# A change to a kernel

A Trainium2 kernel in raw Bass. Each change is traced through the code before it is run; then its result is given, and at the end why.

## The inputs

From the reference program:

~~~python
D_MODEL = 1024
BATCH = 1
SEQ = 256
DEPTH = 1
RET_HEADS = 4
RET_QK_DIM = 128
RET_V_DIM = 256
RET_CHUNK = 128
RET_QK_W = RET_HEADS * RET_QK_DIM
RET_V_W = RET_HEADS * RET_V_DIM
NA_HEADS = 8
NA_HEAD_DIM = 64
NA_W = NA_HEADS * NA_HEAD_DIM
GRID_W = 64
NA_WIN_ROWS = 8
NA_WIN_COLS = 16
NA_Q_BLOCK_COLS = 16
NA_K_BLOCK_COLS = 32
NA_REL_ROWS = 2 * NA_WIN_ROWS - 1
NA_REL_COLS = 2 * NA_WIN_COLS - 1
D_FF = 2816
RMS_EPS = 1e-6
ROPE_BASE = 10000.0
NEG_INF = -1e30
MIX_SPLITS = (RET_QK_W, RET_QK_W, RET_V_W, RET_V_W, NA_W, NA_W, NA_W, D_MODEL, D_MODEL)
MIX_IN_W = sum(MIX_SPLITS)
DEPTH_2 = 2
N_MIXERS = 2
N_MOBA_LAYERS = (DEPTH_2 + 1) // 2
N_DIFF_LAYERS = DEPTH_2 // 2
MOBA_HEAD_DIM = 64
MOBA_HEADS = D_MODEL // MOBA_HEAD_DIM
MOBA_BLOCK = 256
MOBA_TOPK = 3
MOBA_Q_CHUNK = 16
DIFF_HEAD_DIM = 64
DIFF_HEADS = D_MODEL // (2 * DIFF_HEAD_DIM)
DIFF_Q_BLOCK = 128
D_FF_2 = 4 * D_MODEL
ROPE_THETA = 500000.0
MOBA_ROT = MOBA_HEAD_DIM // 4
LN_EPS = 1e-5
def setup_inputs(seed=0):
    out = dict(first_inputs(seed))
    for name, value in second_inputs(seed + 1).items():
        if name != "x":
            out[name + "_2"] = value
    return out
def setup_inputs(seed=0):
    import zlib
    import numpy as np
    out = dict(_drawn_inputs(seed))
    spreads = {}
    factors = {'na_rel_bias': 8.0,
     'ffn2_post_norm': 3.357,
     'diff_lam_q1_2': 5.783,
     'diff_lam_k1_2': 4.168,
     'diff_lam_k2_2': 3.695,
     'diff_subln_g_2': 8.0}
    for name, (base, spread) in spreads.items():
        noise = np.random.default_rng([zlib.crc32(name.encode()), seed]).standard_normal(out[name].shape)
        drawn = base * np.exp(spread * noise) if base else spread * noise
        out[name] = __import__('jax').numpy.asarray(drawn.astype(out[name].dtype))
    for name, factor in factors.items():
        out[name] = (out[name] * factor).astype(out[name].dtype)
    return out
~~~

## The kernel

This version passes the check below. Parts that the changes do not touch are left out, as marked.

~~~python
from contextlib import ExitStack
from dataclasses import dataclass
from typing import Any
import math
import numpy as np
import concourse.bass as bass
from concourse import mybir
ALU = mybir.AluOpType
ACT = mybir.ActivationFunctionType
AX = mybir.AxisListType
F32 = mybir.dt.float32
F32R = mybir.dt.float32r
U32 = mybir.dt.uint32
I32 = mybir.dt.int32
P = 128
SEQ = 256
NT = SEQ // P
D = 1024
KD = D // P
BANK = 512
D_FF = 2816
FF_B = 256
N_FF = D_FF // FF_B
D_MLP = 4096
MLP_B = 512
N_MLP = D_MLP // MLP_B
UNIT = 2048
RING = 4
AHEAD = 3
RET_H, RET_DK, RET_DV = 4, 128, 256
NA_H, NA_D = 8, 64
GRID = 64
REL_R, REL_C = 15, 31
GRID_R = SEQ // GRID
REL_USED = 2 * GRID_R - 1
ROT = 8
HD = 64
RMS_EPS, LN_EPS, SUBLN_EPS = 1e-6, 1e-5, 1e-5
# ... lines 39 to 45 left out
N_MIX = len(MIX_BLOCKS)
QKV_BLOCKS = [("q", 0), ("k", 0), ("v", 0), ("q", 1), ("k", 1), ("v", 1)]
QKV_COL = {"q": 0, "k": D, "v": 2 * D}
U_FFN1 = 0
U_MIX = U_FFN1 + 3 * N_FF
U_FFN2 = U_MIX + 2 * N_MIX + 2 + 4 + 4
U_MOBA = U_FFN2 + 3 * N_FF
U_MLP1 = U_MOBA + 2 * len(QKV_BLOCKS) + 4
U_DIFF = U_MLP1 + 4 * N_MLP
U_MLP2 = U_DIFF + 2 * len(QKV_BLOCKS) + 4
# ... lines 56 to 61 left out
S_FFN1, S_MIX, S_FFN2, S_MOBA, S_MLP1, S_DIFF, S_MLP2 = range(7)
LAST_UNIT = {S_FFN1: U_MIX - 1, S_MIX: U_FFN2 - 1, S_FFN2: U_MOBA - 1, S_MOBA: U_MLP1 - 1, S_MLP1: U_DIFF - 1,
             S_DIFF: U_MLP2 - 1, S_MLP2: N_UNITS - 1}
CH_START = 0
CH_MIX = 8
CH_NA, CH_RET, CH_MERGED = 16, 20, 28
CH_FFN2, CH_MOBA = 36, 44
CH_MOBA_O, CH_MLP1, CH_DIFF, CH_DIFF_O, CH_MLP2 = 52, 60, 68, 76, 84
# ... lines 70 to 76 stand in the diff
             (None, ["O6", "W7"]), (None, ["O7"]), (None, ["T1"]), (14, []), (15, [])]
N_PIECE = 24
LOOP_STEPS = 4
@dataclass
class Count:
    base: int
    per: int = 0
    turn: Any = None
    def __add__(self, n):
        return Count(self.base + n, self.per, self.turn)
    def value(self, scale=1, plus=0):
        v = self.base * scale + plus
        return v if self.turn is None else self.turn * (self.per * scale) + v
    def slot(self, ring=RING):
        assert self.turn is None or self.per % ring == 0
        return self.base % ring
class Steps:
    def __init__(self, sem):
        self.sem, self.n = sem, 0
    def inc(self, ins):
        ins.then_inc(self.sem, 1)
        self.n += 1
    def wait(self, eng):
        eng.wait_ge(self.sem, self.n)
def two_blocks_kernel(nc, d, out):
    with ExitStack() as ctx:
        def sb(name, shape, dt=F32):
            return ctx.enter_context(nc.sbuf_tensor(name, shape, dt))
        def sem(name):
            return ctx.enter_context(nc.semaphore(name))
# ... lines 107 to 110 left out
        xT_hi = sb("xT_hi", [P, KD, SEQ], F32R)
        xT_lo = sb("xT_lo", [P, KD, SEQ], F32R)
# ... lines 113 to 117 left out
        ident = sb("ident", [P, P])
        ones = sb("ones", [P, P])
        vec_cols = sb("vec_cols", [P, 96])
        adab_cols = sb("adab_cols", [P, 96])
        mod_cols = sb("mod_cols", [P, 96])
        c_act = sb("c_act", [P, KD])
# ... lines 124 to 129 left out
        lam_prod = sb("lam_prod", [P, HD])
        subln = sb("subln", [P, P])
        na_mask = sb("na_mask", [P, GRID])
        sq = sb("sq", [P, NT])
# ... lines 134 to 143 stand in the diff
        bst = sb("bst", [P, NT, 2, 6])
        rel_dram = nc.dram_tensor("rel_scratch", (REL_USED * NA_H, GRID * P), F32, kind="Internal").ap()
        mod_dram = nc.dram_tensor("mod_scratch", (96, P), F32, kind="Internal").ap()
        ps = ctx.enter_context(nc.psum_tensor("ps", [P, 8 * BANK], F32))
        def bank(b, n=1):
            return ps[:, b * BANK:(b + n) * BANK]
        def part(off, n, t=None):
# ... lines 151 to 154 left out
        zt = part(2048, NT * D, NT)
# ... lines 156 to 167 left out
        bias = [part(10240, 512, NT), part(10752, 512, NT)]
# ... lines 169 to 176 left out
        o2 = part(8192, 2048, NT)
# ... lines 178 to 183 left out
        vec_rows, adab_rows = area[0:96, 0:P], area[0:96, P:2 * P]
        rel = area[0:REL_USED * NA_H, 11264 - P:11264]
        mod_rows = piece_acc[0:96, 0, 0:P]
        row_a, row_g, row_b = (aux[:, i * D:(i + 1) * D] for i in range(3))
# ... lines 188 to 193 left out
        w_landed = [sem(f"w_landed{i}") for i in range(RING)]
        w_hi, w_lo, w_used = sem("w_hi"), sem("w_lo"), sem("w_used")
        act_done, hid_done = sem("act_done"), sem("hid_done")
# ... lines 197 to 203 stand in the diff
        xsq_done, rstd_x_done = sem("xsq_done"), sem("rstd_x_done")
        proj_out = sem("proj_out")
        rot_done, headT, headT_out = sem("rot_done"), sem("headT"), sem("headT_out")
        mod_landed = [sem("mod_landed0"), sem("mod_landed1")]
# ... lines 208 to 214 stand in the diff
        exponent_done, decay_done = sem("exponent_done"), sem("decay_done")
        ret_s, ret_p, ret_y, ret_sq, ret_out = (sem("ret_" + n) for n in ("scores", "probs", "sums", "squares", "out"))
        gate_rg, gated, half_merged, merged = sem("gate_rg"), sem("gated"), sem("half_merged"), sem("merged")
        rel_zero, rel_in, rel_out, bias_in, bias_done = (
            sem(n) for n in ("rel_zero", "rel_in", "rel_out", "bias_in", "bias_done"))
        at_s, at_m, at_e, at_w, at_t, at_p, at_sq, at_o, at_out = (
            sem("at_" + n) for n in ("scores", "max", "exp", "weights", "weightsT", "weightsT_out", "squares",
                                     "outputs", "outputs_out"))
        mod_fin, mod_T, mod_row, mod_st = sem("mod_fin"), sem("mod_T"), sem("mod_row"), sem("mod_st")
        x_fin, stored = sem("x_fin"), sem("stored")
        block = ctx.enter_context(nc.Block())
        def chunk_off(s, k):
            if s in (S_FFN1, S_FFN2, S_MLP1):
                return (6, 0)[k // 4] * BANK + (k % 4) * SEQ
            return k * SEQ
        @block.sync
        def _(sp):
            def slot_free(u):
                if u.turn is not None or u.base >= RING:
                    sp.wait_ge(w_lo, u.value(1, 1 - RING))
            def unit(u, src, k):
                slot_free(u)
                dst = w_raw[:, u.slot(), :].rearrange("p (k n) -> p k n", k=k)
                sp.dma_start(dst, src).then_inc(w_landed[u.slot()], 32)
            def swiglu_in(u, w, i, half):
                slot_free(u)
                dst = w_raw[:, u.slot(), :].rearrange("p (k g f) -> p k g f", k=4, g=2)
                for g in range(2):
                    src = w[:, 4 * half:4 * half + 4, g, bass.ds(i.value(FF_B), FF_B)]
                    sp.dma_start(dst[:, :, g, :], src).then_inc(w_landed[u.slot()], 16)
            def swiglu(u0, w_in, w_out):
                w_in = w_in.rearrange("(k p) (g f) -> p k g f", p=P, g=2)
                w_out = w_out.rearrange("(b k p) n -> p b k n", p=P, k=2)
                def out_unit(u, i):
                    slot_free(u)
                    dst = w_raw[:, u.slot(), :].rearrange("p (k n) -> p k n", k=2)
                    src = w_out[:, bass.ds(i.value(), 1), :, :].rearrange("p b k n -> p (b k) n")
                    sp.dma_start(dst, src).then_inc(w_landed[u.slot()], 32)
# ... lines 253 to 264 left out
            def mlp(u0, layer):
# ... lines 266 to 269 left out
                def down(u, i, half):
                    src = w_dn[:, bass.ds(i.value(2, half), 1), :, :].rearrange("p b k n -> p (b k) n")
# ... lines 272 to 287 left out
            def qkv_out(u0, w_in, w_out):
                w_in = w_in.rearrange("(k p) n -> p k n", p=P)
                w_out = w_out.rearrange("(k p) n -> p k n", p=P)
                for b, (name, j) in enumerate(QKV_BLOCKS):
                    for half in range(2):
# ... lines 293 to 298 stand in the diff
                for half in range(2):
                    square(U_MIX + 2 * b + half, w_mix, MIX_COLS[name] // BANK + j, half)
            u = U_MIX + 2 * N_MIX
# ... lines 302 to 316 left out
            for t in range(NT):
                sp.wait_ge(x_fin, t + 1)
                sp.dma_start(out[0, t * P:(t + 1) * P, :], x[:, t, :]).then_inc(stored, 16)
            sp.wait_ge(stored, 16 * NT)
        @block.tensor
        def _(pe):
# ... lines 323 to 341 left out
            def down_unit(u, c0, first, last, tile0=False):
# ... lines 343 to 345 left out
                for t in range(NT):
                    tok = slice(t * P, (t + 1) * P)
                    for n in range(2):
                        col = slice(n * BANK, (n + 1) * BANK)
# ... lines 350 to 355 left out
            def transposes(src, col0, n, off0):
                for c in range(n):
                    for t in range(NT):
                        off = off0 + c * SEQ + t * P
                        mm = pe.transpose(ps[:, off:off + P], src[:, t, col0 + c * P:col0 + (c + 1) * P], ident[:, :])
                return mm
# ... lines 362 to 368 stand in the diff
                        if t == NT - 1:
                            mm.then_inc(chunksT, 1)
            def chunks_of(src, col0, n, off0):
                for c in range(n):
                    transposes(src, col0 + c * P, 1, off0 + c * SEQ).then_inc(chunksT, 1)
# ... lines 374 to 379 left out
            def piece_columns(p, i, col):
                pe.wait_ge(mod_step, p.value(KD, KD))
# ... lines 382 to 388 left out
            def swiglu(u0, b0, p0, ch):
# ... lines 390 to 417 left out
                pe.wait_ge(piece_out, p0 + N_FF + 1)
# ... lines 419 to 442 left out
            def proj(u0, pb, b, half, ch):
                if b >= 2 and half == 0:
                    pe.wait_ge(proj_out, pb + b - 1)
                pair = 4 + 2 * (b % 2)
                in_unit(Count(u0 + 2 * b + half), xT, 4 * half, [pair, pair + 1], half == 0, half == 1,
# ... lines 448 to 454 stand in the diff
            pe.wait_ge(ones_set, 1)
            swiglu(U_FFN1, B_FFN1, 0, CH_START)
# ... lines 457 to 550 left out
            pe.wait_ge(ch_lo, CH_RET + KD)
# ... lines 552 to 569 left out
            pe.transpose(ps[0:96, 4 * BANK:4 * BANK + P], mod_cols[:, :], ident[:, :]).then_inc(mod_T, 1)
            x_chunks(S_FFN2, x)
            pe.wait_ge(mod_row, 1)
            def attention(u0, pb, hb, ab, ch, ch_o, diff):
# ... lines 574 to 627 left out
                for slot, events in ATTENTION:
                    if slot is not None and slot < 12:
                        proj(u0, pb, slot // 2, slot % 2, ch)
                    elif slot is not None:
                        half, n = (slot - 12) // 2, (slot - 12) % 2
                        if slot == 12:
                            pe.wait_ge(proj_out, pb + 6)
                            pe.wait_ge(ch_lo, ch_o + 4)
# ... lines 636 to 647 left out
        def _(act):
            def split_hi(u):
                if u.turn is None and u.base >= N_UNITS:
                    return
                act.wait_ge(w_landed[u.slot()], u_landed(u))
                if u.turn is not None or u.base >= RING:
                    act.wait_ge(w_used, u.value(1, 1 - RING))
                act.activation(hi_w[:, u.slot(), :], w_raw[:, u.slot(), :], ACT.Copy).then_inc(w_hi, 1)
# ... lines 656 to 658 left out
            def chunk_his(first, n, off, dst, dst0, scale=None):
                for k in range(n):
                    act.wait_ge(chunksT, first + (k | 1) + 1)
                    src = ps[:, off(k):off(k) + SEQ]
                    act.activation(dst[:, dst0 + k, :], src, ACT.Copy,
                                   scale=1.0 if scale is None else scale[:, k:k + 1]).then_inc(ch_act, 1)
            def chunk_affine(s, j):
                first = CH_AFTER[s]
                for k in range(KD):
                    act.wait_ge(chunksT, first + (k | 1) + 1)
                    if k >= 2:
                        act.wait_ge(ch_lo, first + k - 1)
# ... lines 671 to 676 stand in the diff
                        act.wait_ge(tile0_done, s + 1)
                    else:
                        act.wait_ge(w_used, LAST_UNIT[s] + 1)
                    act.activation(zt[:, t, :], bank(base + 2 * t, 2), ACT.Square,
                                   accum_out=sq[:, t:t + 1]).then_inc(sq_done, 1)
# ... lines 682 to 688 stand in the diff
                def activation(b, i):
                    act.wait_ge(w_used, unit_of(b, i))
                    if b.turn is not None or i >= 1:
                        act.wait_ge(hid_done, b.value())
                    for t in range(NT):
                        pair = 4 + 2 * (i % 2)
                        ins = act.activation(act_s[:, t, 0:FF_B], ps[:, (pair + t) * BANK:(pair + t) * BANK + FF_B],
                                             ACT.Silu, scale=rstd_x[:, t:t + 1])
                    ins.then_inc(act_done, 1)
# ... lines 698 to 724 left out
            def mlp(u0, b0):
# ... lines 726 to 728 left out
                def activation(b, i):
                    act.wait_ge(w_used, units(b, i, 2 if i == 0 else 0))
                    if b.turn is not None or i >= 1:
                        act.wait_ge(hid_done, b.value())
                    pair = 4 + 2 * (i % 2)
                    act.activation(act_s, bank(pair, 2).rearrange("p (t n) -> p t n", t=NT), ACT.Relu)\
                       .then_inc(act_done, 1)
# ... lines 736 to 754 left out
                for i in range(N_MLP - 3, N_MLP - 1):
                    step(Count(u0 + 2 + 4 * i), Count(b0 + i), i)
# ... lines 757 to 775 stand in the diff
            x_squares(S_FFN1, 2)
            def mix_out(b):
                name, j = MIX_BLOCKS[b]
                act.wait_ge(w_used, U_MIX + 2 * b + 2)
# ... lines 780 to 790 left out
                col = slice(j * BANK, (j + 1) * BANK)
                for t in range(NT):
                    dst = {"rq": stage[0][:, t, :], "rk": stage[1][:, t, :], "nq": stage[0][:, t, :],
# ... lines 794 to 798 left out
            for slot in range(2 * N_MIX):
# ... lines 800 to 807 left out
                if 0 <= slot - 11 < RET_H:
# ... lines 809 to 813 left out
                    for t in range(NT):
                        off = (2 + h % 2) * BANK + t * RET_DV
                        ins = act.activation(squares_of[:, t, :], ps[:, off:off + RET_DV], ACT.Square,
                                             accum_out=head_sq[:, h % 2, t:t + 1])
# ... lines 818 to 851 left out
            act.activation(mod_rows[:, :], ps[0:96, 4 * BANK:4 * BANK + P], ACT.Copy).then_inc(mod_row, 1)
            chunk_affine(S_FFN2, 0)
            def attention(u0, pb, hb, ab, ch_o, diff):
                def project_out(b):
# ... lines 856 to 860 left out
                    for t in range(NT):
                        dst = v2[:, t, j * BANK:(j + 1) * BANK] if name == "v" else stage2[n % 2][:, t, :]
                        ins = act.activation(dst, bank(4 + 2 * (b % 2) + t), ACT.Copy)
                    ins.then_inc(proj_out, 1)
                def weights_out(c):
# ... lines 866 to 868 left out
                    act.activation(probsT[:, 0:n], ps[:, 2 * BANK:2 * BANK + n], ACT.Copy).then_inc(at_p, 1)
                def exps(c):
# ... lines 871 to 875 left out
                    for e in range(2):
                        for t in range(NT):
                            pr = probs[:, e * 3 * P:e * 3 * P + P] if t == 0 else probs[:, e * 3 * P + P:(e + 1) * 3 * P]
                            ins = act.activation(pr, pr, ACT.Exp, bias=top[:, e, t:t + 1],
                                                 accum_out=total[:, c % 2, 2 * e + t:2 * e + t + 1])
                    ins.then_inc(at_e, 1)
                def squares(c):
                    act.wait_ge(at_o, ab + c + 1)
                    act.wait_ge(at_sq, c)
                    act.wait_ge(at_out, ab + c)
# ... lines 886 to 895 stand in the diff
                        if event[0] == "W":
                            weights_out(int(event[1:]))
                    for event in before:
                        if event[0] == "S":
                            exps(int(event[1:]))
# ... lines 901 to 918 stand in the diff
        def _(vec):
            steps = Steps(vec_step)
            def then(ins):
                steps.inc(ins)
                steps.wait(vec)
            def split_lo(u):
                if u.turn is None and u.base >= N_UNITS:
                    return
                vec.wait_ge(w_hi, u.value(1, 1))
                vec.tensor_tensor(lo_w[:, u.slot(), :], w_raw[:, u.slot(), :], hi_w[:, u.slot(), :].bitcast(F32),
                                  ALU.subtract).then_inc(w_lo, 1)
            def chunk_los(first, n, off, hi, lo, dst0, scale=None):
                for k in range(n):
                    vec.wait_ge(ch_act, first + (k | 1) + 1)
                    src = ps[:, off(k):off(k) + SEQ]
                    h = hi[:, dst0 + k, :].bitcast(F32)
                    if scale is None:
                        ins = vec.tensor_tensor(lo[:, dst0 + k, :], src, h, ALU.subtract)
                    else:
                        ins = vec.scalar_tensor_tensor(out=lo[:, dst0 + k, :], in0=src, scalar=scale[:, k:k + 1],
                                                       in1=h, op0=ALU.mult, op1=ALU.subtract)
                    ins.then_inc(ch_lo, 1)
# ... lines 941 to 947 left out
            def rsqrt(dst, src, n, scale, eps):
                v, i, y, h = (newton[:, j, 0:n] for j in range(4))
                then(vec.tensor_scalar(v, src, scale, eps, ALU.mult, ALU.add))
                then(vec.tensor_scalar(i.bitcast(U32), v.bitcast(U32), 1, None, ALU.logical_shift_right))
                then(vec.tensor_scalar(y.bitcast(I32), i.bitcast(I32), -1.0, float(0x5F3759DF), ALU.mult, ALU.add))
                for step in range(3):
                    then(vec.tensor_tensor(h, y, y, ALU.mult))
                    then(vec.scalar_tensor_tensor(out=h, in0=h, scalar=-0.5, in1=v, op0=ALU.mult, op1=ALU.mult))
                    then(vec.scalar_tensor_tensor(out=dst if step == 2 else y, in0=h, scalar=1.5, in1=y,
                                                  op0=ALU.add, op1=ALU.mult))
            def x_factor(n):
                vec.wait_ge(xsq_done, NT * n)
                rsqrt(rstd_x[:, :], sq_x[:, :], NT, 1.0 / D, RMS_EPS)
                vec.engine_nop().then_inc(rstd_x_done, 1)
            def rms_update(s, n, base, row, weight):
                vec.wait_ge(sq_done, NT * (n + 1))
                rsqrt(rstd[:, :], sq[:, :], NT, 1.0 / D, RMS_EPS)
                vec.wait_ge(ld_row, 16 * (n + 1))
                for t in range(NT):
# ... lines 967 to 973 stand in the diff
                        vec.wait_ge(tile0_done, s + 1)
                        vec.wait_ge(ld_row, 16 * 3 * (n + 2))
# ... lines 976 to 979 left out
                    z = zt[:, t, :]
                    then(vec.tensor_tensor(z, bank(base + 2 * t, 2), row_a, ALU.mult))
                    then(vec.scalar_tensor_tensor(out=z, in0=x[:, t, :], scalar=ALPHA, in1=z, op0=ALU.mult, op1=ALU.add))
                    for c in range(2):
# ... lines 984 to 997 stand in the diff
                vec.tensor_tensor(hT_lo[:, 0:chunks, :], src.rearrange("p (c n) -> p c n", c=chunks),
                                  hT_hi[:, 0:chunks, :].bitcast(F32), ALU.subtract).then_inc(hidT_lo, 1)
            def piece_half(p, half):
# ... lines 1001 to 1005 left out
                for k in range(4):
# ... lines 1007 to 1010 left out
                    else:
                        vec.wait_ge(mod_step, p.value(KD, c))
# ... lines 1013 to 1015 left out
            def piece_result(p, i, col, more=0):
                vec.wait_ge(piece_cols, p.value(1, 1 + more))
                off = (5 + 2 * (i % 2)) * BANK + col
                vec.tensor_tensor(mod_cols[:, bass.ds(p.value(4), 4)], ps[:, off:off + 4],
                                  adab_cols[:, bass.ds(p.value(4), 4)], ALU.add).then_inc(piece_out, 1)
            def swiglu(u0, b0, p0):
# ... lines 1022 to 1052 left out
                with vec.Fori(0, (N_FF - 3) // LOOP_STEPS) as turn:
                    for j in range(LOOP_STEPS):
# ... lines 1055 to 1061 stand in the diff
                    if b.turn is not None or i >= 1:
                        vec.wait_ge(hidT, b.value())
# ... lines 1064 to 1075 left out
                with vec.Fori(0, (N_MLP - 4) // 2) as turn:
                    for j in range(2):
                        step(Count(u0 + 6 + 4 * j, 8, turn), Count(b0 + 1 + j, 2, turn), 1 + j)
# ... lines 1079 to 1086 stand in the diff
            for i in range(2):
                then(vec.tensor_tensor(lam_prod[:, :], lam_in[:, 2 * i, :], lam_in[:, 2 * i + 1, :], ALU.mult))
                ins = vec.tensor_reduce(lam[:, i:i + 1], lam_prod[:, :], AX.X, ALU.add)
# ... lines 1090 to 1102 stand in the diff
            then(vec.reciprocal(tmp, tmp))
            then(vec.tensor_tensor(s, z, tmp, ALU.mult))
# ... lines 1105 to 1111 left out
            then(vec.tensor_tensor(lam[:, 0:1], lam[:, 3:4], lam[:, 2:3], ALU.subtract))
            then(vec.tensor_scalar(lam[:, 0:1], lam[:, 0:1], -LAMBDA_INIT, None, ALU.add))
            then(vec.tensor_scalar(subln[:, :], subln[:, :], 1.0 - LAMBDA_INIT, None, ALU.mult))
            vec.wait_ge(c_done, 1)
# ... lines 1116 to 1121 stand in the diff
                if 0 <= slot - 15 < NA_H:
                    h = slot - 15
# ... lines 1124 to 1166 left out
                if slot in (5, 6, 10, 11):
# ... lines 1168 to 1171 left out
                    vec.scalar_tensor_tensor(out=decays[h % 2], in0=relu_t[1], scalar=decay[:, RET_H + h:RET_H + h + 1],
                                             in1=decay_tmp, op0=ALU.mult, op1=ALU.add).then_inc(exponent_done, 1)
# ... lines 1174 to 1180 stand in the diff
                                                head_rstd[:, t:t + 1], None, ALU.mult)
                    ins.then_inc(ret_out, 1)
                if slot in (16, 18):
# ... lines 1184 to 1186 left out
                    col = slice(j * BANK, (j + 1) * BANK)
                    vec.tensor_tensor(y_nat[:, :, col], y_nat[:, :, col], silu_rg[j], ALU.mult).then_inc(gated, 1)
                if 0 <= slot - 17 < NA_H:
# ... lines 1190 to 1192 left out
                    src = ps[:, 3 * BANK:3 * BANK + NT * NA_D].rearrange("p (t n) -> p t n", t=NT)
# ... lines 1194 to 1220 left out
            chunk_los(CH_MERGED, 4, lambda k: 6 * BANK + k * SEQ, hT_hi, hT_lo, 0)
            split_lo(Count(u + 5 + AHEAD))
            merge(1)
            split_lo(Count(u + 6 + AHEAD))
# ... lines 1225 to 1233 stand in the diff
            mods = mod_cols[:, :].rearrange("p (l g k) -> p l g k", l=2, g=6)
            for g in (1, 4):
                then(vec.tensor_scalar(mods[:, :, g:g + 2, :], mods[:, :, g:g + 2, :], 1.0, None, ALU.add))
# ... lines 1237 to 1240 left out
            for j in range(1, 4):
                layer, g = (0, 3) if j == 1 else (1, 3 * (j - 2))
                vec.tensor_tensor(aff_a[:, j, :], ln_g[:, j - 1, :], mods[:, layer, g + 1, :], ALU.mult)
                then(vec.tensor_tensor(aff_b[:, j, :], ln_b[:, j - 1, :], mods[:, layer, g + 1, :], ALU.mult))
                ins = vec.tensor_tensor(aff_b[:, j, :], aff_b[:, j, :], mods[:, layer, g, :], ALU.add)
# ... lines 1246 to 1251 stand in the diff
                    vec.wait_ge(proj_out, pb + 3 * (n // 2) + n % 2 + 1)
                    if n == 0:
                        vec.wait_ge(ld_tab, 16 * 5)
# ... lines 1255 to 1264 left out
                    vec.tensor_tensor(b, tm[2], tm[3], ALU.add).then_inc(rot_done, 1)
                def heads_out(n):
# ... lines 1267 to 1269 left out
                    dst = [q2T[0], k2T[0], q2T[1], k2T[1]][n]
                    vec.tensor_copy(dst, bank(0, 2).rearrange("p (c n) -> p c n", c=4)).then_inc(headT_out, 1)
                def scores(c):
# ... lines 1273 to 1276 left out
                    src = bank(0, 2).rearrange("p (e n) -> p e n", e=2)[:, :, 0:3 * P]
                    dst = probs.rearrange("p (e n) -> p e n", e=2)
# ... lines 1279 to 1284 left out
                def combine(c):
# ... lines 1286 to 1293 left out
                    for t in range(NT):
                        second = probs[:, 3 * P:6 * P][:, tiles[t]]
                        ins = vec.scalar_tensor_tensor(out=probs_w[:, tiles[t]], in0=second, scalar=inv[:, 2 + t:3 + t],
                                                       in1=probs_w[:, tiles[t]], op0=ALU.mult, op1=ALU.add)
                    ins.then_inc(at_w, 1)
                def outputs(c):
# ... lines 1300 to 1311 stand in the diff
                            vec.wait_ge(at_p, ab + c + 2)
                        then(vec.reciprocal(inv[:, :], total[:, c % 2, :]))
                        factor = inv[:, :].rearrange("p (e t) -> p e t", e=2).unsqueeze(3).broadcast_to([P, 2, NT, HD])
                        ins = vec.tensor_tensor(
                            o2[:, :, c * P:(c + 1) * P].rearrange("p t (e n) -> p e t n", e=2),
                            ps[:, off:off + 4 * HD].rearrange("p (e t n) -> p e t n", e=2, t=NT), factor, ALU.mult)
                    ins.then_inc(at_out, 1)
# ... lines 1319 to 1324 stand in the diff
                        n = int(event[1:])
                        if event[0] == "O":
# ... lines 1327 to 1352 stand in the diff
        def _(pool):
            pool.memset(ones[:, :], 1.0).then_inc(ones_set, 1)
# ... lines 1355 to 1365 stand in the diff
                const(lam_in[:, i, :], d[name].to_broadcast([P, HD]))
            const(subln[:, :], d["diff_subln_g_2"].to_broadcast([P, P]))
            const(na_mask[:, :], d["na_mask"])
            def row(dst, src):
                pool.dma_start(dst, src.to_broadcast([P, D])).then_inc(ld_row, 16)
            def modulation(layer):
                w = d["ada_w_2"][layer].rearrange("(k p) n -> p k n", p=P)
                p0 = layer * (N_PIECE // 2)
                def piece(p, i):
                    for half in range(2):
                        if p.turn is not None or p.base >= 1:
                            pool.wait_ge(mod_step, p.value(KD, 4 * half + 4 - KD))
                        dst = aux[:, half * UNIT:(half + 1) * UNIT].rearrange("p (k n) -> p k n", k=4)
                        src = w[:, 4 * half:4 * half + 4, bass.ds(i.value(BANK), BANK)]
                        pool.dma_start(dst, src).then_inc(mod_landed[half], 16)
# ... lines 1381 to 1391 left out
            pool.dma_start(rel_dram.rearrange("r (q c) -> r q c", c=P),
                           rel.unsqueeze(1).broadcast_to([REL_USED * NA_H, GRID, P])).then_inc(rel_out, 16)
            pool.wait_ge(rel_out, 16)
            def bias_of(h):
                if h >= 2:
                    pool.wait_ge(at_m, h - 1)
                for r in range(GRID_R):
                    src = bass.AP(tensor=rel_dram.tensor, offset=(h * REL_USED + GRID_R - 1 - r) * GRID * P + GRID - 1,
                                  ap=[[P - 1, GRID], [GRID * P, GRID_R], [1, GRID]])
                    rows = slice((r % 2) * GRID, (r % 2 + 1) * GRID)
                    dst = bias[h % 2][rows, r // 2, :].rearrange("p (k c) -> p k c", c=GRID)
                    pool.dma_start(dst, src).then_inc(bias_in, 16)
# ... lines 1404 to 1407 left out
            pool.wait_ge(mod_step, KD * N_PIECE // 2)
            row(row_a, d["mix_post_norm"])
            for i in range(2):
                pool.dma_start(relu_t[i], d["relu_t"][i]).then_inc(ld_tab, 16)
# ... lines 1412 to 1421 stand in the diff
            pool.dma_start(mod_dram, mod_rows[:, :]).then_inc(mod_st, 16)
            pool.wait_ge(mod_st, 16)
            for n, s in enumerate((S_MOBA, S_MLP1, S_DIFF, S_MLP2)):
                layer, j = n // 2, n % 2
                r0 = 48 * layer + 24 * j + 16
                row(row_a, mod_dram[r0:r0 + KD, :].rearrange("k p -> (k p)").unsqueeze(0))
                row(row_g, d["ln_g_2"][layer, j:j + 1, :])
                row(row_b, d["ln_b_2"][layer, j:j + 1, :])
# ... lines 1430 to 1436 stand in the diff
                    pool.tensor_tensor(x[:, t, :], x[:, t, :], row_b, ALU.add).then_inc(x_new, 1)
                pool.wait_ge(x_new, NT * (n + 1))
# ... lines 1439 to 1472 left out
~~~

## The check

Each version is built for the chip and then run in the instruction-level simulator with its race detector on. The run must end, and the outputs must be finite and agree with the reference within bounds. A version can fail by a data race, a semaphore race, a deadlock, NaN or inf, wrong values, a read of memory that it has not written, or a refusal by the build. The simulator fills memory that was never written with NaN and refuses most reads of bytes that still belong to an earlier tile. The race detector takes semaphore waits and drains, with what follows from them, as order. Queue order serves between TensorE's matmuls and transposes, except in the row-tile case below; on another engine it does not order a compute instruction's write after an earlier compute instruction's read, whatever the distance. It also counts as data races, when nothing orders them, two engines on one PSUM bank and 32-partition quadrant, reads included; two matmuls from different row tiles of one tiling mode into one bank and quadrant; and two Pool instructions in which different Q7 cores both read or both write the same 16 partitions, the cores being counted from each operand's start partition. A wait on an engine's compute instruction covers its earlier compute instructions. Most reads of SBUF or PSUM bytes last written under another tensor's name are refused, padding included.

## Change 1, to the kernel above

~~~diff
--- before.py
+++ after.py
@@ -70,7 +70,8 @@
 CH_AFTER = {-1: CH_START, S_FFN1: CH_MIX, S_MIX: CH_FFN2, S_FFN2: CH_MOBA, S_MOBA: CH_MLP1, S_MLP1: CH_DIFF,
             S_DIFF: CH_MLP2}
 C_F1, C_MIX, C_F2, C_C, C_LNG, C_LNB = 0, 8, 16, 24, 32, 64
-CONST_LOADS = 16 * 15
+VEC_LOADS = 16 * 7
+CONST_LOADS = 16 * 8
 ATTENTION = [(0, []), (1, []), (2, ["H0"]), (3, []), (4, ["H1"]), (5, ["S0"]), (6, ["W0", "S1"]),
              (7, ["O0", "W1", "S2"]), (8, ["O1", "W2", "S3"]), (9, ["O2", "W3", "H2"]), (10, ["O3", "H3"]),
              (11, ["T0", "S4"]), (12, ["W4", "S5"]), (13, ["O4", "W5", "S6"]), (None, ["O5", "W6", "S7"]),
@@ -134,10 +135,11 @@
         rstd = sb("rstd", [P, NT])
         sq_x = sb("sq_x", [P, NT])
         rstd_x = sb("rstd_x", [P, NT])
-        newton = sb("newton", [P, 4, NT])
+        newton = sb("newton", [P, 4, 4 * NT])
         moments = sb("moments", [P, NT, 2])
-        head_sq = sb("head_sq", [P, 2, NT])
-        head_rstd = sb("head_rstd", [P, NT])
+        head_sq = sb("head_sq", [P, 4, NT])
+        head_rstd = sb("head_rstd", [P, 4 * NT])
+        shift = sb("shift", [P, 1])
         top = sb("top", [P, 2, NT])
         total = sb("total", [P, 2, 4])
         inv = sb("inv", [P, 4])
@@ -197,7 +199,8 @@
         hidT, hidT_hi, hidT_lo = sem("hidT"), sem("hidT_hi"), sem("hidT_lo")
         tile0_done = sem("tile0_done")
         sq_done = sem("sq_done")
-        norm_done = sem("norm_done")
+        norm_done = [sem("norm_done0"), sem("norm_done1")]
+        shift_done = sem("shift_done")
         chunksT = sem("chunksT")
         ch_act, ch_lo = sem("ch_act"), sem("ch_lo")
         x_new = sem("x_new")
@@ -208,7 +211,7 @@
         mod_step = sem("mod_step")
         piece_cols, piece_out = sem("piece_cols"), sem("piece_out")
         vec_step, act_step, pool_step = sem("vec_step"), sem("act_step"), sem("pool_step")
-        ld_x, ld_const, ld_row, ld_tab = sem("ld_x"), sem("ld_const"), sem("ld_row"), sem("ld_tab")
+        ld_x, ld_vec, ld_const, ld_row, ld_tab = sem("ld_x"), sem("ld_vec"), sem("ld_const"), sem("ld_row"), sem("ld_tab")
         ones_set = sem("ones_set")
         vecT, vec_out, c_done = sem("vecT"), sem("vec_out"), sem("c_done")
         small_exp, small_in = sem("small_exp"), sem("small_in")
@@ -293,6 +296,7 @@
                         square(u0 + 2 * b + half, w_in, QKV_COL[name] // BANK + j, half)
                 for i in range(4):
                     square(u0 + 2 * len(QKV_BLOCKS) + i, w_out, i % 2, i // 2)
+            sp.wait_ge(ld_x, 16 * (NT + 1))
             swiglu(U_FFN1, d["ffn1_w_in"][0], d["ffn1_w_out"][0])
             w_mix = d["w_mix_in"][0].rearrange("(k p) n -> p k n", p=P)
             for b, (name, j) in enumerate(MIX_BLOCKS):
@@ -362,7 +366,7 @@
             def x_chunks(s, src):
                 for t in range(NT):
                     if s >= 0:
-                        pe.wait_ge(norm_done, NT * s + t + 1)
+                        pe.wait_ge(norm_done[t], s + 1)
                     for k in range(KD):
                         off = chunk_off(s, k) + t * P
                         mm = pe.transpose(ps[:, off:off + P], src[:, t, k * P:(k + 1) * P], ident[:, :])
@@ -448,7 +452,7 @@
                         ch if b == 0 else None)
             pe.wait_ge(ld_x, 16 * (NT + 1))
             x_chunks(-1, x)
-            pe.wait_ge(ld_const, CONST_LOADS)
+            pe.wait_ge(ld_vec, VEC_LOADS)
             pe.transpose(ps[:, 6 * BANK:6 * BANK + 96], vec_rows[:, :], ident[0:96, 0:96])
             pe.transpose(ps[:, 7 * BANK:7 * BANK + 96], adab_rows[:, :], ident[0:96, 0:96]).then_inc(vecT, 1)
             pe.wait_ge(vec_out, 1)
@@ -671,6 +675,10 @@
                     off = chunk_off(s, k)
                     act.activation(affine[k % 2], ps[:, off:off + SEQ], ACT.Identity, scale=aff_a[:, j, k:k + 1],
                                    bias=aff_b[:, j, k:k + 1]).then_inc(ch_act, 1)
+            def normalise_tile0(n):
+                act.wait_ge(shift_done, n + 1)
+                act.activation(zt[:, 0, :], zt[:, 0, :], ACT.Identity, scale=rstd[:, 0:1], bias=shift[:, :])\
+                   .then_inc(norm_done[0], 1)
             def out_squares(s, base):
                 for t in range(NT):
                     if t == 0:
@@ -682,7 +690,7 @@
             def x_squares(s, n):
                 for t in range(NT):
                     if s >= 0:
-                        act.wait_ge(norm_done, NT * s + t + 1)
+                        act.wait_ge(norm_done[t], s + 1)
                     act.activation(zt[:, t, :], x[:, t, :], ACT.Square,
                                    accum_out=sq_x[:, t:t + 1]).then_inc(xsq_done, 1)
             def swiglu(u0, b0, n):
@@ -757,19 +765,25 @@
                 hidden_hi(Count(b0 + N_MLP - 1), N_MLP - 1)
                 for half in range(2):
                     split_hi(Count(u0 + 4 * N_MLP - 2 + AHEAD + half))
+            act.dma_start(ident[:, :], d["ident"]).then_inc(ld_x, 16)
             for t in range(NT):
                 act.dma_start(x[:, t, :], d["x"][0, t * P:(t + 1) * P, :]).then_inc(ld_x, 16)
-            act.dma_start(ident[:, :], d["ident"]).then_inc(ld_x, 16)
-            act.wait_ge(ld_x, 16 * (NT + 1))
+            def vector(dst, src):
+                act.dma_start(dst, src).then_inc(ld_vec, 16)
+            for col, name in ((C_F1, "ffn1_pre_norm"), (C_MIX, "mix_pre_norm"), (C_F2, "ffn2_pre_norm"), (C_C, "c_2")):
+                vector(vec_rows[col:col + KD, :], d[name].rearrange("o (k p) -> (o k) p", p=P))
+            vector(vec_rows[C_LNG:C_LNG + 4 * KD, :], d["ln_g_2"].rearrange("l j (k p) -> (l j k) p", p=P))
+            vector(vec_rows[C_LNB:C_LNB + 4 * KD, :], d["ln_b_2"].rearrange("l j (k p) -> (l j k) p", p=P))
+            vector(adab_rows[:, :], d["ada_b_2"].rearrange("l (k p) -> (l k) p", p=P))
+            act.wait_ge(vec_out, 1)
+            chunk_his(CH_START, KD, lambda k: chunk_off(-1, k), xT_hi, 0, vec_cols[:, C_F1:C_F1 + KD])
+            for u in range(AHEAD):
+                split_hi(Count(u))
             x_squares(-1, 1)
+            act.activation(c_act[:, :], vec_cols[:, C_C:C_C + KD], ACT.Silu).then_inc(c_done, 1)
             act.wait_ge(small_in, 2)
             act.activation(dk[:, 1, :], dk[:, 0, :], ACT.Exp, scale=-1.0).then_inc(small_exp, 1)
             act.activation(lam[:, 2:4], lam[:, 0:2], ACT.Exp).then_inc(small_exp, 1)
-            for u in range(AHEAD):
-                split_hi(Count(u))
-            act.wait_ge(vec_out, 1)
-            chunk_his(CH_START, KD, lambda k: chunk_off(-1, k), xT_hi, 0, vec_cols[:, C_F1:C_F1 + KD])
-            act.activation(c_act[:, :], vec_cols[:, C_C:C_C + KD], ACT.Silu).then_inc(c_done, 1)
             swiglu(U_FFN1, B_FFN1, 1)
             out_squares(S_FFN1, 0)
             chunk_his(CH_MIX, KD, lambda k: chunk_off(S_FFN1, k), xT_hi, 0, vec_cols[:, C_MIX:C_MIX + KD])
@@ -886,10 +900,15 @@
                     for t in range(NT):
                         off = 3 * BANK + SEQ + t * P
                         ins = act.activation(squares_of[:, t, 0:P], ps[:, off:off + P], ACT.Square,
-                                             accum_out=head_sq[:, 0, t:t + 1])
+                                             accum_out=head_sq[:, c % 4, t:t + 1])
                     ins.then_inc(at_sq, 1)
                 before = []
                 for slot, events in ATTENTION:
+                    for event in before:
+                        if event[0] == "T":
+                            half = int(event[1:])
+                            base = 4 * BANK if half == 0 else 0
+                            chunk_his(ch_o + 4 * half, 4, lambda k: base + k * SEQ, xT_hi, 4 * half)
                     if slot is not None and 2 <= slot <= 12 and slot % 2 == 0:
                         project_out(slot // 2 - 1)
                     for event in before:
@@ -901,18 +920,17 @@
                     for event in before:
                         if event[0] == "O" and diff:
                             squares(int(event[1:]))
-                        if event[0] == "T":
-                            half = int(event[1:])
-                            base = 4 * BANK if half == 0 else 0
-                            chunk_his(ch_o + 4 * half, 4, lambda k: base + k * SEQ, xT_hi, 4 * half)
                     if slot is not None:
                         split_hi(Count(u0 + slot + AHEAD))
                     before = events
             attention(U_MOBA, PB_MOBA, 4, NA_H, CH_MOBA_O, False)
+            normalise_tile0(0)
             chunk_affine(S_MOBA, 1)
             mlp(U_MLP1, B_MLP1)
+            normalise_tile0(1)
             chunk_affine(S_MLP1, 2)
             attention(U_DIFF, PB_DIFF, 8, NA_H + 8, CH_DIFF_O, True)
+            normalise_tile0(2)
             chunk_affine(S_DIFF, 3)
             mlp(U_MLP2, B_MLP2)
         @block.vector
@@ -967,7 +985,7 @@
                     then(vec.scalar_tensor_tensor(out=zt[:, t, :], in0=bank(base + 2 * t, 2), scalar=rstd[:, t:t + 1],
                                                   in1=row, op0=ALU.mult, op1=ALU.mult))
                     vec.scalar_tensor_tensor(out=x[:, t, :], in0=zt[:, t, :], scalar=weight, in1=x[:, t, :],
-                                             op0=ALU.mult, op1=ALU.add).then_inc(norm_done, 1)
+                                             op0=ALU.mult, op1=ALU.add).then_inc(norm_done[t], 1)
             def layer_norm(s, n, base):
                 for t in range(NT):
                     if t == 0:
@@ -984,14 +1002,19 @@
                         ins = vec.bn_stats(bst[:, t, c, :], zt[:, t, c * BANK:(c + 1) * BANK])
                     then(ins)
                     then(vec.bn_aggr(moments[:, t, :], bst[:, t, :, :].rearrange("p c n -> p (c n)")))
-                    rsqrt(rstd[:, t:t + 1], moments[:, t, 1:2], 1, 1.0, LN_EPS)
-                    ins = vec.tensor_scalar(z, z, moments[:, t, 0:1], rstd[:, t:t + 1], ALU.subtract, ALU.mult)
-                    if s != S_MLP2:
-                        ins.then_inc(norm_done, 1)
-                        continue
-                    then(ins)
-                    then(vec.tensor_tensor(z, z, row_g, ALU.mult))
-                    vec.tensor_tensor(x[:, t, :], z, row_b, ALU.add).then_inc(x_fin, 1)
+                rsqrt(rstd[:, :], moments[:, :, 1], NT, 1.0, LN_EPS)
+                if s != S_MLP2:
+                    vec.scalar_tensor_tensor(out=shift[:, :], in0=moments[:, 0, 0:1], scalar=-1.0, in1=rstd[:, 0:1],
+                                             op0=ALU.mult, op1=ALU.mult).then_inc(shift_done, 1)
+                    vec.tensor_scalar(zt[:, 1, :], zt[:, 1, :], moments[:, 1, 0:1], rstd[:, 1:2], ALU.subtract,
+                                      ALU.mult).then_inc(norm_done[1], 1)
+                    return
+                for t in range(NT):
+                    z = zt[:, t, :]
+                    then(vec.scalar_tensor_tensor(out=z, in0=z, scalar=moments[:, t, 0:1], in1=row_g,
+                                                  op0=ALU.subtract, op1=ALU.mult))
+                    vec.scalar_tensor_tensor(out=x[:, t, :], in0=z, scalar=rstd[:, t:t + 1], in1=row_b,
+                                             op0=ALU.mult, op1=ALU.add).then_inc(x_fin, 1)
             def hidden_lo(b, i, chunks):
                 vec.wait_ge(hidT_hi, b.value(1, 1))
                 src = ps[:, (4 + 2 * (i % 2)) * BANK:(4 + 2 * (i % 2)) * BANK + chunks * SEQ]
@@ -1055,7 +1078,6 @@
                         step(Count(u0 + 8 + 3 * j, 3 * LOOP_STEPS, turn), Count(b0 + 2 + j, LOOP_STEPS, turn), 2 + j)
                 hidden_lo(Count(b0 + N_FF - 1), N_FF - 1, 2)
                 piece_result(Count(p0 + N_FF), 0, 0)
-                split_lo(Count(u0 + 3 * N_FF - 1 + AHEAD))
             def mlp(u0, b0):
                 def product(b, i):
                     vec.wait_ge(act_done, b.value(1, 1))
@@ -1079,8 +1101,14 @@
                 for i in range(N_MLP - 3, N_MLP - 1):
                     step(Count(u0 + 2 + 4 * i), Count(b0 + i), i)
                 hidden_lo(Count(b0 + N_MLP - 1), N_MLP - 1, 4)
-                for half in range(2):
-                    split_lo(Count(u0 + 4 * N_MLP - 2 + AHEAD + half))
+                split_lo(Count(u0 + 4 * N_MLP - 2 + AHEAD))
+            vec.wait_ge(vecT, 1)
+            then(vec.tensor_copy(vec_cols[:, :], ps[:, 6 * BANK:6 * BANK + 96]))
+            vec.tensor_copy(adab_cols[:, :], ps[:, 7 * BANK:7 * BANK + 96]).then_inc(vec_out, 1)
+            chunk_los(CH_START, KD, lambda k: chunk_off(-1, k), xT_hi, xT_lo, 0, vec_cols[:, C_F1:C_F1 + KD])
+            for u in range(AHEAD):
+                split_lo(Count(u))
+            x_factor(1)
             vec.wait_ge(ld_const, CONST_LOADS)
             then(vec.tensor_scalar(dk[:, 5, :], decay[:, :], -1.0, None, ALU.mult))
             vec.tensor_tensor(dk[:, 0, :], decay[:, :], dk[:, 5, :], ALU.max).then_inc(small_in, 1)
@@ -1090,13 +1118,6 @@
                 if i == 0:
                     then(ins)
             ins.then_inc(small_in, 1)
-            vec.wait_ge(vecT, 1)
-            then(vec.tensor_copy(vec_cols[:, :], ps[:, 6 * BANK:6 * BANK + 96]))
-            vec.tensor_copy(adab_cols[:, :], ps[:, 7 * BANK:7 * BANK + 96]).then_inc(vec_out, 1)
-            for u in range(AHEAD):
-                split_lo(Count(u))
-            chunk_los(CH_START, KD, lambda k: chunk_off(-1, k), xT_hi, xT_lo, 0, vec_cols[:, C_F1:C_F1 + KD])
-            x_factor(1)
             vec.wait_ge(small_exp, 2)
             z, s, w, acc, tmp = dk[:, 1, :], dk[:, 2, :], dk[:, 3, :], dk[:, 4, :], dk[:, 5, :]
             then(vec.tensor_scalar(tmp, z, 2.0, None, ALU.add))
@@ -1116,6 +1137,7 @@
             swiglu(U_FFN1, B_FFN1, 0)
             rms_update(S_FFN1, 0, 0, row_ffn, 0.5)
             chunk_los(CH_MIX, KD, lambda k: chunk_off(S_FFN1, k), xT_hi, xT_lo, 0, vec_cols[:, C_MIX:C_MIX + KD])
+            split_lo(Count(U_MIX + AHEAD - 1))
             x_factor(2)
             vec.wait_ge(ld_tab, 16 * 3)
             for slot in range(2 * N_MIX):
@@ -1174,7 +1196,7 @@
                 if 0 <= slot - 11 < RET_H:
                     h = slot - 11
                     vec.wait_ge(ret_sq, h + 1)
-                    rsqrt(head_rstd[:, :], head_sq[:, h % 2, :], NT, 1.0 / RET_DV, RMS_EPS)
+                    rsqrt(head_rstd[:, 0:NT], head_sq[:, h % 2, :], NT, 1.0 / RET_DV, RMS_EPS)
                     for t in range(NT):
                         off = (2 + h % 2) * BANK + t * RET_DV
                         ins = vec.tensor_scalar(y_nat[:, t, h * RET_DV:(h + 1) * RET_DV], ps[:, off:off + RET_DV],
@@ -1225,9 +1247,9 @@
             split_lo(Count(u + 7 + AHEAD))
             chunk_los(CH_MERGED + 4, 4, lambda k: k * SEQ, xT_hi, xT_lo, 4)
             split_lo(Count(u + 8 + AHEAD))
-            split_lo(Count(u + 9 + AHEAD))
             rms_update(S_MIX, 1, 4, row_a, 1.0)
             chunk_los(CH_FFN2, KD, lambda k: chunk_off(S_MIX, k), xT_hi, xT_lo, 0, vec_cols[:, C_F2:C_F2 + KD])
+            split_lo(Count(U_FFN2 + AHEAD - 1))
             x_factor(3)
             swiglu(U_FFN2, B_FFN2, N_PIECE // 2)
             vec.wait_ge(piece_out, N_PIECE)
@@ -1246,6 +1268,7 @@
             ins.then_inc(mod_fin, 1)
             rms_update(S_FFN2, 2, 0, row_ffn, 0.5)
             chunk_splits(S_FFN2)
+            split_lo(Count(U_MOBA + AHEAD - 1))
             def attention(u0, pb, hb, ab, ch_o, diff):
                 def rotate(n):
                     buf = stage2[n % 2]
@@ -1300,12 +1323,15 @@
                     off = 3 * BANK + SEQ
                     if diff:
                         vec.wait_ge(at_sq, c + 1)
-                        rsqrt(head_rstd[:, :], head_sq[:, 0, :], NT, 1.0 / P, SUBLN_EPS)
-                        for t in range(NT):
-                            ins = vec.scalar_tensor_tensor(out=o2[:, t, c * P:(c + 1) * P],
-                                                           in0=ps[:, off + t * P:off + (t + 1) * P],
-                                                           scalar=head_rstd[:, t:t + 1], in1=subln[:, :],
-                                                           op0=ALU.mult, op1=ALU.mult)
+                        ins = vec.tensor_tensor(o2[:, :, c * P:(c + 1) * P],
+                                                ps[:, off:off + NT * P].rearrange("p (t n) -> p t n", t=NT),
+                                                subln[:, :].unsqueeze(1).broadcast_to([P, NT, P]), ALU.mult)
+                        if c % 4 == 3:
+                            then(ins)
+                            rsqrt(head_rstd[:, :], head_sq.rearrange("p c t -> p (c t)"), 4 * NT, 1.0 / P, SUBLN_EPS)
+                            four = o2[:, :, (c - 3) * P:(c + 1) * P].rearrange("p t (c n) -> p t c n", c=4)
+                            factor = head_rstd.rearrange("p (c t) -> p t c", t=NT).unsqueeze(3)
+                            ins = vec.tensor_tensor(four, four, factor.broadcast_to([P, NT, 4, P]), ALU.mult)
                     else:
                         vec.wait_ge(at_o, ab + c + 1)
                         if c % 4 < 3:
@@ -1319,6 +1345,11 @@
                 before = []
                 for slot, events in ATTENTION:
                     for event in before:
+                        if event[0] == "T":
+                            n = int(event[1:])
+                            base = 4 * BANK if n == 0 else 0
+                            chunk_los(ch_o + 4 * n, 4, lambda k: base + k * SEQ, xT_hi, xT_lo, 4 * n)
+                    for event in before:
                         if event[0] == "S":
                             scores(int(event[1:]))
                     for event in before:
@@ -1327,26 +1358,26 @@
                             outputs(n)
                         if event[0] == "H":
                             heads_out(n)
-                        if event[0] == "T":
-                            base = 4 * BANK if n == 0 else 0
-                            chunk_los(ch_o + 4 * n, 4, lambda k: base + k * SEQ, xT_hi, xT_lo, 4 * n)
                     if slot in (2, 4, 8, 10):
                         rotate((2, 4, 8, 10).index(slot))
                     for event in before:
                         if event[0] == "S" and diff:
                             combine(int(event[1:]))
-                    if slot is not None:
+                    if slot is not None and slot < 15:
                         split_lo(Count(u0 + slot + AHEAD))
                     before = events
             attention(U_MOBA, PB_MOBA, 4, NA_H, CH_MOBA_O, False)
             layer_norm(S_MOBA, 0, 4)
             chunk_splits(S_MOBA)
+            split_lo(Count(U_MLP1 + AHEAD - 1))
             mlp(U_MLP1, B_MLP1)
             layer_norm(S_MLP1, 1, 0)
             chunk_splits(S_MLP1)
+            split_lo(Count(U_DIFF + AHEAD - 1))
             attention(U_DIFF, PB_DIFF, 8, NA_H + 8, CH_DIFF_O, True)
             layer_norm(S_DIFF, 2, 4)
             chunk_splits(S_DIFF)
+            split_lo(Count(U_MLP2 + AHEAD - 1))
             mlp(U_MLP2, B_MLP2)
             layer_norm(S_MLP2, 3, 0)
         @block.gpsimd
@@ -1355,11 +1386,6 @@
             pool.memset(rel[:, :], 0.0).then_inc(rel_zero, 1)
             def const(dst, src):
                 pool.dma_start(dst, src).then_inc(ld_const, 16)
-            for col, name in ((C_F1, "ffn1_pre_norm"), (C_MIX, "mix_pre_norm"), (C_F2, "ffn2_pre_norm"), (C_C, "c_2")):
-                const(vec_rows[col:col + KD, :], d[name].rearrange("o (k p) -> (o k) p", p=P))
-            const(vec_rows[C_LNG:C_LNG + 4 * KD, :], d["ln_g_2"].rearrange("l j (k p) -> (l j k) p", p=P))
-            const(vec_rows[C_LNB:C_LNB + 4 * KD, :], d["ln_b_2"].rearrange("l j (k p) -> (l j k) p", p=P))
-            const(adab_rows[:, :], d["ada_b_2"].rearrange("l (k p) -> (l k) p", p=P))
             const(decay[:, 0:RET_H], d["ret_decay_fwd"].to_broadcast([P, RET_H]))
             const(decay[:, RET_H:2 * RET_H], d["ret_decay_bwd"].to_broadcast([P, RET_H]))
             for i, name in enumerate(("diff_lam_q1_2", "diff_lam_k1_2", "diff_lam_q2_2", "diff_lam_k2_2")):
@@ -1412,10 +1438,10 @@
             pool.dma_start(rot1.rearrange("p c t n -> p (c t n)"), d["rot1"]).then_inc(ld_tab, 16)
             for h in range(NA_H):
                 bias_of(h)
-            pool.wait_ge(norm_done, NT * (S_MIX + 1))
+            pool.wait_ge(norm_done[1], S_MIX + 1)
             row(row_ffn, d["ffn2_post_norm"])
             modulation(1)
-            pool.wait_ge(norm_done, NT * (S_FFN2 + 1))
+            pool.wait_ge(norm_done[1], S_FFN2 + 1)
             pool.dma_start(causal, d["causal"]).then_inc(ld_tab, 16)
             pool.dma_start(rot2.rearrange("p c t n -> p (c t n)"), d["rot2"]).then_inc(ld_tab, 16)
             pool.wait_ge(mod_row, 1)
@@ -1430,7 +1456,7 @@
                 if s == S_MLP2:
                     continue
                 for t in range(NT):
-                    pool.wait_ge(norm_done, NT * s + t + 1)
+                    pool.wait_ge(norm_done[t], s + 1)
                     pool.wait_ge(ld_row, 16 * 3 * (n + 2))
                     pool.tensor_tensor(x[:, t, :], zt[:, t, :], row_g, ALU.mult).then_inc(pool_step, 1)
                     pool.wait_ge(pool_step, NT * n + t + 1)
~~~

### Trace

1. Hunks in order.
   - Constants: `VEC_LOADS = 16 * 7`, `CONST_LOADS = 16 * 8`.
   - Buffers: `newton` to 4*NT columns, `head_sq` [P,4,NT], `head_rstd` [P,8], new `shift` [P,1].
   - Semaphores: `norm_done` split per tile; new `shift_done`, `ld_vec`.
   - SP waits `ld_x` 48 before the weights. PE waits `norm_done[t]` at s+1, and `ld_vec`.
   - ACT: `normalise_tile0`; start reordered, with seven vector DMAs; squares go to slot c%4; T events come first.
   - Vector: `layer_norm` uses one rsqrt for both tiles; the last `split_lo` of each phase moves behind the chunk splits; start reordered; differential outputs scaled per four heads; T first.
   - Pool: seven loads removed, waits renamed.

2. Load counts. ACT issues four norm/c rows, LNG, LNB and adab: 7 x 16 = 112 = `VEC_LOADS`. Pool keeps two decays, four lambdas, `subln` and `na_mask`: 8 x 16 = 128. `ld_x` gets ident plus two tiles, 48 = 16*(NT+1). All waits are for the full totals, so no partial DMA count is relied on. The small total growth of the buffers is tens of bytes per partition.

3. ACT lost `act.wait_ge(ld_x, 16 * (NT + 1))`. Can `x_squares(-1, 1)` read `x` before it lands? ACT first waits `vec_out` 1. Vector raises that after `vecT`, which PE raises after waiting `ld_x` 48. The read is ordered transitively. `vec_rows` and `adab_rows` occupy area columns 0..255, while `zt` starts at 2048 and `rel` at 11264-128; the new DMAs touch neither. PE reads them after `ld_vec` 112.

4. Start order, tested for a cycle.
   - ACT: `vec_out`, `chunk_his` 8, hi 0..2, squares (xsq 2), `c_done`, wait `small_in` 2, exps.
   - Vector: `vecT`, `vec_out`, `chunk_los` 8, lo 0..2, `x_factor(1)` waits xsq 2, `ld_const` 128, `small_in` 1 and 2, wait `small_exp` 2, later `c_done`.
   - Each wait is met by something earlier on the other side. SP's weights need only `ld_x`, then slots.
   - PSUM: chunks lie in banks 0-3 (`k * SEQ`), vectors in 6 and 7. Within a bank the `(k | 1) + 1` waits let Vector read only after both ACT reads. No shared bank.

5. Moved `split_lo`. Are numbers lost or out of order?
   - FFN1: removed u0+33-1+3 = u0+35; added U_MIX+2 = u0+35.
   - Mix: removed u+9+3 = u+12; U_FFN2 = u+10, added u+12.
   - FFN2: U_MOBA+2, the same distance.
   - Attention: slot 15 skipped, u0+18; U_MLP1 = u0+16, added u0+18.
   - MLP1: kept u0+32-2+3 = u0+33; added U_DIFF+2 = u0+34.
   - MLP2: its unit is beyond N_UNITS and returns.
   - Each addition precedes the next phase's first split, so `w_lo` stays in unit order.

6. Can the delay deadlock? With next phase U, `w_lo` stands at U+2 while unit U+2 waits. PE's units up to U-1 are covered, as are U and U+1. Vector's layer norm and `chunk_los` need PE's old units, the transposes and ACT's copies. ACT's `split_hi(U+2)` needs `w_used` >= U-1 and a landing whose SP wait is `w_lo` >= U-1; both hold. `split_hi(U+3)` needs `w_lo` >= U at SP. No wait for `w_lo` U+3 stands in front of the chunks. The `lo_w` slot is free because ACT's `w_hi` followed its `w_used` wait.

7. `layer_norm`, s = S_MOBA, n = 0. Each tile writes z under `then`, runs `bn_stats` and `then(bn_aggr)`. `rsqrt` reads `moments[:, :, 1]`, [P,2], and ends in `then`. `shift` = -mean*rstd raises `shift_done` to 1. ACT waits n+1 = 1 and computes z*rstd - mean*rstd in place: the same value as before. Vector writes only tile 1, with its `bn_stats` reads already drained by `then`. Scale and bias as [P,1] operands are legal on ACT.

8. `norm_done[0]` now has two incrementing engines. Is that a semaphore race? Vector makes 1, 2, 3 (FFN1, MIX, FFN2); ACT makes 4, 5, 6, each after a `shift_done` that Vector raised after its own three. The increments are totally ordered. PE waits 4 for S_MOBA = 3. `norm_done[1]` is raised by Vector only. Pool's waits for `norm_done[1]` at 2 and 3 cover tile 0, since Vector's tile 0 instruction is earlier.

9. Pool overwrites `x[:, 0, :]` after `norm_done[0]`. Has Vector finished reading x tile 0? ACT's increment follows `shift_done`, which follows that read. Pool reads the finished `zt`. The next layer norm's rewrite of `shift`, `rstd` and `zt` tile 0 is behind `tile0_done`, which PE raises after it passed `norm_done[0]`. ACT's reads are thus closed against it.

10. S_MLP2: (z-mean)*g under `then`, then *rstd + b into x. This equals the old formula. x tile reads are older than several `then` waits, and `x_fin` follows the write.

11. Differential outputs.
   - c = 0: ACT writes `head_sq[:, 0]`, `at_sq` 1; Vector waits 1, multiplies PSUM bank 3 by `subln` into o2, raises `at_out`.
   - c = 3: `then(ins)`, rsqrt over 8 entries in (c t) order, factor rearranged to (t c), then the in-place multiply raises `at_out`.
   - c = 4: ACT rewrites slot 0. Has the rsqrt read it? `act.wait_ge(at_out, ab + c)` needs head 3's increment, after the rsqrt.
   - c = 7 repeats on columns 512..1023.
   - Shapes are [P,2,4,128]; the surviving MoBA line already uses three free dims on this instruction. One PSUM input only. The same `at_sq`/`at_out` waits keep ACT and Vector apart in bank 3.
   - PE's T0 wait line is left out; T0 reads heads 0..3 and follows O3 in the table, whose increment now marks the scaled result.

12. T moved first. At slot 12, ACT writes `xT_hi[0:4]` before `project_out(5)`, which used to supply a `w_used` wait. Can PE's block 5 still be reading xT? The copies wait `chunksT` from T0, which the table puts after slot 11, and matmuls complete in order on TensorE (the Trainium skill, "TensorE: Matmul & The Clock Gate"). Vector's lo writes follow `ch_act`. T0 is in banks 4-5, block 5 in 6-7. PE slot 12 waits `proj_out` pb+6 and `ch_lo` ch_o+4, and both are produced without needing slot 12. `scores(4)` after T0 follows PE's own order. T1 at slot 14 stands alone in its list.

13. `head_sq.rearrange` and `head_rstd.rearrange` are called on tensor handles. The programming model writes `tensor.rearrange` in this way, so no refusal follows from the printed lines. The retention rsqrt is cut to `head_rstd[:, 0:NT]`, matching its n.

14. Weighing: no fault was met. The riskiest new access is ACT's in-place rewrite of `zt[:, 0, :]`, closed by `act.wait_ge(shift_done, n + 1)` before it and `norm_done[0]` after it. The remaining doubt lies in left-out waits such as T0's and in handle methods. The forecast is a pass.

Verdict before the run: it passes the check (chance of passing: 87 in 100).

### Result

The version passed the check.

## Why change 1 passed

A near version failed with a semaphore race:

~~~text
SemaphoreRace: SP (I-53) waits for semaphore $135 ld_x >= 32, which can be met by Activation (I-5757) (incremented it to 16), Activation (I-5758) (incremented it to 32) and also by Activation (I-5758) (incremented it to 32), Activation (I-5759) (incremented it to 48): on hardware the wait may pass after either.
~~~

From that version to this one:

~~~diff
--- before.py
+++ after.py
@@ -297,5 +297,5 @@
                 for i in range(4):
                     square(u0 + 2 * len(QKV_BLOCKS) + i, w_out, i % 2, i // 2)
-            sp.wait_ge(ld_x, 16 * NT)
+            sp.wait_ge(ld_x, 16 * (NT + 1))
             swiglu(U_FFN1, d["ffn1_w_in"][0], d["ffn1_w_out"][0])
             w_mix = d["w_mix_in"][0].rearrange("(k p) n -> p k n", p=P)
@@ -766,7 +766,7 @@
                 for half in range(2):
                     split_hi(Count(u0 + 4 * N_MLP - 2 + AHEAD + half))
+            act.dma_start(ident[:, :], d["ident"]).then_inc(ld_x, 16)
             for t in range(NT):
                 act.dma_start(x[:, t, :], d["x"][0, t * P:(t + 1) * P, :]).then_inc(ld_x, 16)
-            act.dma_start(ident[:, :], d["ident"]).then_inc(ld_x, 16)
             def vector(dst, src):
                 act.dma_start(dst, src).then_inc(ld_vec, 16)
~~~

The easiest place to break was the new SP wait on `ld_x`. Three DMAs issued by ACT share that semaphore: `ident` and two tiles of `x`, each with `.then_inc(ld_x, 16)`. No wait stands between them to order their increments on it.

The near version had SP wait `16 * NT` = 32. Its message says that 32 can be met after I-5757 and I-5758, or after I-5758 and I-5759. So the wait does not say which two loads have landed, and it is a semaphore race.

The passing version waits `16 * (NT + 1)` = 48, the sum of all increments ever made on `ld_x`. Only all three completions can reach it. The rule comes from the message; the Trainium skill's DMA page agrees that completion is not FIFO per issuing engine and that an intermediate value does not tell which bytes have landed.

The other edit, `ident` issued before the tiles, does not cure a wait for 32: any two of three could still fill it (not run alone).

The new `ld_vec` and reduced `ld_const` waits keep the same rule: 7 x 16 = 112 and 8 x 16 = 128, each the full total. The split `norm_done[0]` has two incrementing engines, but ACT's increments follow `act.wait_ge(shift_done, n + 1)`.

On a chip. No chip run of this version is shown, and a pass in the simulator leaves that open.

The trace in hindsight. The forecast was right. Step 2 decided it: "no partial DMA count is relied on", with 48, 112 and 128 all full totals.

Step 12 holds: `(None, ["T1"])` comes before `(14, [])`, so ACT and Vector handle T1 at slot 14, and it stands alone in its list. Step 2 is slightly off on size: `newton` grows by 96 bytes per partition, `head_sq` by 16, `head_rstd` by 24, and `shift` adds 4, so the growth is 140 bytes, not tens of bytes. Nothing in the forecast rests on it.

Step 11 left open PE's T0 wait, which is left out, and step 12 rests on the table for PE's order. Step 13 left open the handle `rearrange` calls; the pass settles that the build takes them, and that the simulator finds no fault in the left-out waits. Step 14 named the `zt` rewrite as riskiest; the failing neighbour lay at `ld_x`.

To carry over. When a change adds a wait on a semaphore shared by several DMAs in flight, check that each increment it does not count is ordered after the wait or after the increments it counts, since otherwise the count can be met by different subsets of the loads.
